# A change to a kernel

A Trainium2 kernel in Tile. Each change is traced through the code before it is run; then its result is given, and at the end why.

## The reference

~~~python
import jax, jax.numpy as jnp
from jax import lax
import numpy as np
D_MODEL = 1024
BATCH = 1
SEQ = 512
DEPTH = 1
GRID_W = 64
EPS = 1e-6
NEG_INF = -1e30
NA_HEADS = 8
NA_HEAD_DIM = 64
NA_WIN_H = 8
NA_WIN_W = 16
NA_QBLOCK_W = 16
NA_BAND_W = NA_QBLOCK_W + NA_WIN_W
NA_WIDTH = NA_HEADS * NA_HEAD_DIM
MLA_HEADS = 8
MLA_QK_NOPE = 64
MLA_QK_ROPE = 32
MLA_V_DIM = 64
MLA_Q_LORA = 256
MLA_KV_LORA = 128
MLA_QBLOCK = 128
MLA_WIDTH = MLA_HEADS * MLA_V_DIM
ROPE_THETA = 10000.0
MIX_WIDTH = NA_WIDTH + MLA_WIDTH
D_IN = 3 * NA_WIDTH + MLA_Q_LORA + MLA_KV_LORA + MLA_QK_ROPE
D_FF = 2816
kernel_name = "hybrid_na_mla_macaron_block"
def rms_norm(x, g):
    xf = x.astype(jnp.float32)
    y = xf * lax.rsqrt(jnp.mean(xf * xf, axis=-1, keepdims=True) + EPS)
    return (y * g.astype(jnp.float32)).astype(x.dtype)
def swiglu(h, w_gu, w_down):
    gate, up = jnp.split(h @ w_gu, 2, axis=-1)
    return (jax.nn.silu(gate) * up) @ w_down
def grid_rope_tables(seq):
    t = jnp.arange(seq)
    row = (t // GRID_W).astype(jnp.float32)
    col = (t % GRID_W).astype(jnp.float32)
    n_freq = MLA_QK_ROPE // 4
    inv_freq = 1.0 / (ROPE_THETA ** (jnp.arange(n_freq, dtype=jnp.float32) / n_freq))
    ang = jnp.concatenate([row[:, None] * inv_freq[None, :], col[:, None] * inv_freq[None, :]], axis=-1)
    return jnp.cos(ang), jnp.sin(ang)
def apply_rope(x, cos, sin):
    xf = x.astype(jnp.float32)
    x1, x2 = jnp.split(xf, 2, axis=-1)
    return jnp.concatenate([x1 * cos - x2 * sin, x2 * cos + x1 * sin], axis=-1).astype(x.dtype)
def neighbourhood_attention(q, k, v, rpb):
    B, S, H, D = q.shape
    R = S // GRID_W
    KH = min(NA_WIN_H, R)
    NCB = GRID_W // NA_QBLOCK_W
    rows = jnp.arange(R)
    row_start = jnp.clip(rows - KH // 2, 0, R - KH)
    key_rows = row_start[:, None] + jnp.arange(KH)
    c0 = jnp.arange(NCB) * NA_QBLOCK_W
    band_start = jnp.clip(c0 - NA_WIN_W // 2, 0, GRID_W - NA_BAND_W)
    key_cols = band_start[:, None] + jnp.arange(NA_BAND_W)
    q_cols = c0[:, None] + jnp.arange(NA_QBLOCK_W)
    win_start = jnp.clip(q_cols - NA_WIN_W // 2, 0, GRID_W - NA_WIN_W)
    kc = key_cols[:, None, :]
    col_mask = (kc >= win_start[..., None]) & (kc < win_start[..., None] + NA_WIN_W)
    row_off = key_rows - rows[:, None] + (NA_WIN_H - 1)
    col_off = jnp.clip(kc - q_cols[:, :, None] + (NA_WIN_W - 1), 0, 2 * NA_WIN_W - 2)
    bias = rpb.astype(jnp.float32)[:, row_off[:, None, None, :, None], col_off[None, :, :, None, :]]
    bias = bias.transpose(1, 2, 0, 3, 4, 5)
    bias = jnp.where(col_mask[:, None, :, None, :], bias, NEG_INF)
    qg = q.reshape(B, R, NCB, NA_QBLOCK_W, H, D)
    ridx = key_rows[:, None, :, None]
    cidx = key_cols[None, :, None, :]
    kg = k.reshape(B, R, GRID_W, H, D)[:, ridx, cidx]
    vg = v.reshape(B, R, GRID_W, H, D)[:, ridx, cidx]
    s = jnp.einsum('brnqhd,brnijhd->brnhqij', qg, kg).astype(jnp.float32) * (D ** -0.5)
    s = s + bias[None]
    sh = s.shape
    p = jax.nn.softmax(s.reshape(sh[:-2] + (sh[-2] * sh[-1],)), axis=-1).reshape(sh)
    o = jnp.einsum('brnhqij,brnijhd->brnqhd', p.astype(v.dtype), vg)
    return o.reshape(B, S, H * D)
def latent_attention(c_q, c_kv, k_rope, q_norm_g, w_uq, kv_norm_g, w_ukv, cos, sin):
    B, S, _ = c_q.shape
    H = MLA_HEADS
    q = (rms_norm(c_q, q_norm_g) @ w_uq).reshape(B, S, H, MLA_QK_NOPE + MLA_QK_ROPE)
    q_nope, q_rot = jnp.split(q, [MLA_QK_NOPE], axis=-1)
    kv = (rms_norm(c_kv, kv_norm_g) @ w_ukv).reshape(B, S, H, MLA_QK_NOPE + MLA_V_DIM)
    k_nope, v = jnp.split(kv, [MLA_QK_NOPE], axis=-1)
    q_rot = apply_rope(q_rot, cos[:, None, :], sin[:, None, :])
    k_rot = apply_rope(k_rope, cos, sin)
    scale = (MLA_QK_NOPE + MLA_QK_ROPE) ** -0.5
    nqb = S // MLA_QBLOCK
    def block(args):
        qn, qr = args
        s = (jnp.einsum('bqhd,bkhd->bhqk', qn, k_nope)
             + jnp.einsum('bqhd,bkd->bhqk', qr, k_rot)).astype(jnp.float32) * scale
        p = jax.nn.softmax(s, axis=-1)
        return jnp.einsum('bhqk,bkhd->bqhd', p.astype(v.dtype), v)
    qn_b = q_nope.reshape(B, nqb, MLA_QBLOCK, H, MLA_QK_NOPE).swapaxes(0, 1)
    qr_b = q_rot.reshape(B, nqb, MLA_QBLOCK, H, MLA_QK_ROPE).swapaxes(0, 1)
    o = lax.map(block, (qn_b, qr_b))
    return o.swapaxes(0, 1).reshape(B, S, H * MLA_V_DIM)
def setup_inputs(seed: int = 0) -> dict:
    key = jax.random.key(seed)
    ks = iter(jax.random.split(key, 32))
    def w(shape, fan_in):
        return jax.random.normal(next(ks), shape, jnp.float32) * (fan_in ** -0.5)
    def gain(n):
        return 1.0 + 0.05 * jax.random.normal(next(ks), (DEPTH, n), jnp.float32)
    L = DEPTH
    return {
        "x": jax.random.normal(next(ks), (BATCH, SEQ, D_MODEL), jnp.float32),
        "ffn1_pre_g": gain(D_MODEL),
        "ffn1_w_gu": w((L, D_MODEL, 2 * D_FF), D_MODEL),
        "ffn1_w_down": w((L, D_FF, D_MODEL), D_FF),
        "ffn1_post_g": gain(D_MODEL),
        "mix_pre_g": gain(D_MODEL),
        "w_in": w((L, D_MODEL, D_IN), D_MODEL),
        "na_rpb": 0.1 * jax.random.normal(next(ks), (L, NA_HEADS, 2 * NA_WIN_H - 1, 2 * NA_WIN_W - 1), jnp.float32),
        "mla_q_norm_g": gain(MLA_Q_LORA),
        "mla_w_uq": w((L, MLA_Q_LORA, MLA_HEADS * (MLA_QK_NOPE + MLA_QK_ROPE)), MLA_Q_LORA),
        "mla_kv_norm_g": gain(MLA_KV_LORA),
        "mla_w_ukv": w((L, MLA_KV_LORA, MLA_HEADS * (MLA_QK_NOPE + MLA_V_DIM)), MLA_KV_LORA),
        "na_out_norm_g": gain(NA_WIDTH),
        "mla_out_norm_g": gain(MLA_WIDTH),
        "w_out": w((L, MIX_WIDTH, D_MODEL), MIX_WIDTH),
        "mix_post_g": gain(D_MODEL),
        "ffn2_pre_g": gain(D_MODEL),
        "ffn2_w_gu": w((L, D_MODEL, 2 * D_FF), D_MODEL),
        "ffn2_w_down": w((L, D_FF, D_MODEL), D_FF),
        "ffn2_post_g": gain(D_MODEL),
    }
def reference(x, ffn1_pre_g, ffn1_w_gu, ffn1_w_down, ffn1_post_g, mix_pre_g, w_in, na_rpb,
              mla_q_norm_g, mla_w_uq, mla_kv_norm_g, mla_w_ukv, na_out_norm_g, mla_out_norm_g,
              w_out, mix_post_g, ffn2_pre_g, ffn2_w_gu, ffn2_w_down, ffn2_post_g):
    B, S, _ = x.shape
    cos, sin = grid_rope_tables(S)
    split_at = [NA_WIDTH, 2 * NA_WIDTH, 3 * NA_WIDTH,
                3 * NA_WIDTH + MLA_Q_LORA, 3 * NA_WIDTH + MLA_Q_LORA + MLA_KV_LORA]
    h = x
    for l in range(DEPTH):
        f = swiglu(rms_norm(h, ffn1_pre_g[l]), ffn1_w_gu[l], ffn1_w_down[l])
        h = h + 0.5 * rms_norm(f, ffn1_post_g[l])
        z = rms_norm(h, mix_pre_g[l]) @ w_in[l]
        q_na, k_na, v_na, c_q, c_kv, k_rope = jnp.split(z, split_at, axis=-1)
        hs = (B, S, NA_HEADS, NA_HEAD_DIM)
        o_na = neighbourhood_attention(q_na.reshape(hs), k_na.reshape(hs), v_na.reshape(hs), na_rpb[l])
        o_mla = latent_attention(c_q, c_kv, k_rope, mla_q_norm_g[l], mla_w_uq[l],
                                 mla_kv_norm_g[l], mla_w_ukv[l], cos, sin)
        mixed = jnp.concatenate([rms_norm(o_na, na_out_norm_g[l]),
                                 rms_norm(o_mla, mla_out_norm_g[l])], axis=-1) @ w_out[l]
        h = h + rms_norm(mixed, mix_post_g[l])
        f = swiglu(rms_norm(h, ffn2_pre_g[l]), ffn2_w_gu[l], ffn2_w_down[l])
        h = h + 0.5 * rms_norm(f, ffn2_post_g[l])
    return h
_drawn_inputs = setup_inputs
def setup_inputs(seed=0):
    import zlib
    import numpy as np
    out = dict(_drawn_inputs(seed))
    spreads = {}
    factors = {'ffn2_post_g': 3.595}
    for name, (base, spread) in spreads.items():
        noise = np.random.default_rng([zlib.crc32(name.encode()), seed]).standard_normal(out[name].shape)
        drawn = base * np.exp(spread * noise) if base else spread * noise
        out[name] = __import__('jax').numpy.asarray(drawn.astype(out[name].dtype))
    for name, factor in factors.items():
        out[name] = (out[name] * factor).astype(out[name].dtype)
    return out
~~~

## The kernel

This version passes the check below. Parts that the changes do not touch are left out, as marked.

~~~python
import math
from bisect import bisect_left, bisect_right
from contextlib import ExitStack
from heapq import heapify, heappop, heappush
import numpy as np
import concourse.bass as bass
import concourse.tile as tile
from concourse import mybir
from concourse._compat import with_exitstack
F32 = mybir.dt.float32
F32R = mybir.dt.float32r
AF = mybir.ActivationFunctionType
ALU = mybir.AluOpType
AX = mybir.AxisListType
P = 128
D = 1024
S = 512
NT = S // P
KD = D // P
FF = 2816
NFC = FF // P
GW = 64
GR = 8
EPS = 1e-6
NH = 8
TAIL = 4
class Ring:
    def __init__(self, items):
        self.items = items
        self.i = 0
    def get(self):
        r = self.items[self.i % len(self.items)]
        self.i += 1
        return r
class Plan:
    ahead, margin = 250, 0
    TAIL = {"ACT": 95, "DVE": 75, "POOL": 45, "PE": 176}
    LAG = {"ACT": 60, "DVE": 50, "POOL": 85, "PE": 120, "SP": 60}
    def __init__(self, tc):
        self.tc, self.ops, self.maps = tc, [], {}
        nc = tc.nc
        self.engines = {"ACT": nc.scalar, "DVE": nc.vector, "POOL": nc.gpsimd, "PE": nc.tensor, "SP": nc.sync}
    def engine(self, name):
        plan = self
        class Engine:
            def __getattr__(self, op):
                return lambda *a, **k: plan.add(name, op, a, k)
        return Engine()
    @staticmethod
    def runs(x):
        name, ap = x.tensor.name, [list(d) for d in x.ap]
        kind = name.rsplit("_", 1)[0]
        if kind in ("h1", "h2", "gd0", "gd1"):
            n = math.prod(c for _, c in ap)
            return [((kind, 0), [(x.offset, x.offset + n)])]
        if kind not in ("m32", "memr", "psum"):
            return []
        pitch, parts = ap[0]
        p0, o = divmod(x.offset, pitch)
        runs = [(o, o + 1)]
        for step, c in sorted(ap[1:], key=lambda d: abs(d[0])):
# ... lines 62 to 67 left out
            else:
                runs = sorted((a + step * i, b + step * i) for i in range(c) for a, b in runs)
        if kind == "psum":
            return [((kind, 0), sorted({(a // 512 * 512, (b + 511) // 512 * 512) for a, b in runs}))]
        halves = [i for i in range(2) if p0 < 64 * i + 64 and p0 + parts > 64 * i]
        return [((kind, i), runs) for i in halves]
    def touch(self, n, key, lo, hi, write, deps):
# ... lines 75 to 80 left out
        for i in range(bisect_left(starts, lo), bisect_left(starts, hi)):
            w, readers = pieces[i]
            if w is not None and w != n:
                deps.add(w)
            if write:
                deps.update(r for r in readers if r != n)
                pieces[i] = (n, ())
            elif not readers or readers[-1] != n:
                pieces[i] = (w, readers + (n,))
    def add(self, eng, op, a, k):
        is_ap = lambda x: hasattr(x, "ap") and hasattr(x, "offset")
        outs = [x for x in (*a[:1], k.get("out"), k.get("accum_out")) if x is not None and is_ap(x)]
        ins = [x for x in (*a[1:], *(v for n, v in k.items() if n not in ("out", "accum_out"))) if is_ap(x)]
        n, deps = len(self.ops), set()
        for x in ins:
            for key, runs in self.runs(x):
                for lo, hi in runs:
                    self.touch(n, key, lo, hi, key[0] == "psum", deps)
        for x in outs:
            for key, runs in self.runs(x):
                for lo, hi in runs:
                    self.touch(n, key, lo, hi, True, deps)
        cols = max(math.prod(c for _, c in list(x.ap)[1:]) for x in outs[:1] + ins)
        kind = lambda x: x.tensor.name.rsplit("_", 1)[0]
        size = math.prod(c for _, c in list(outs[0].ap))
        big = [x for x in ins if math.prod(c for _, c in list(x.ap)[1:]) > 1]
        in_sb = sum(kind(x) != "psum" for x in big)
        tail, lock, dma = self.TAIL.get(eng, 0), False, 0
        if op == "dma_start":
            run = min(list(x.ap)[-1][1] for x in (outs[0], ins[0]))
            dma = 4 * size / (300 if run >= 1024 else 280 if run >= 512 else 230 if run >= 256 else 180 if run >= 128 else 60)
            busy, tail = (330 if eng == "SP" else 400 if eng == "ACT" else 1000), 0
        elif eng == "PE":
            busy = max(109, (cols + 32) / 2.4) * (1 + (op == "matmul" and a[1].dtype == F32))
            tail += cols / 2.4 - busy
        else:
            fix, per = {"ACT": (190, 0.834) if in_sb else (132, 0.872), "DVE": (140, 1.045), "POOL": (90, 1.0)}[eng]
            if ALU.pow in a:
                fix, per = 390, 160
            elif eng == "POOL" and in_sb > 1:
                fix, per = (130, 2.2) if cols > 256 else (300, 1.2)
            fix += 90 * (AF.Exp in a) + 1280 * (cols == 1 and (AF.Exp in a or AF.Silu in a)) + 45 * (op == "scalar_tensor_tensor")
            if k.get("accum_out") is not None:
                fix += 195 if eng == "ACT" else 75
            busy = fix + per * cols - tail
            in_psum = sum(kind(x) == "psum" for x in big + outs)
            lock = in_sb > 1 or in_sb and (eng == "POOL" or not in_psum and eng == "DVE")
        self.ops.append((eng, op, a, k, deps, busy, tail, lock, dma))
    def place(self, prio, back):
        ops, n = self.ops, len(self.ops)
        left, after = self.left[back][:], self.after[back]
# ... lines 132 to 141 left out
        while done < n:
# ... lines 143 to 146 left out
            p, i = ready[e][0]
            if e != "PE" and e != "SP" and soon[e]:
                c = min(((q, s, j) for s, q, j in soon[e] if s < t + max(min(ops[i][5], self.ahead), 0 if e != "POOL" else ops[i][5]/2)), default=(p, 0, i))
                if c[0] < p - self.margin:
                    p, i = c[0], c[2]
# ... lines 152 to 157 left out
            if lk:
                s = max(s, lock)
                lock = s + busy
            if e == "PE" and not back:
                if s > idle + 1900:
                    warm = s + 3400
# ... lines 164 to 168 left out
            if xfer:
# ... lines 170 to 174 left out
                else:
# ... lines 176 to 178 left out
                    if e != "SP":
                        end = min(end, x + 2 * xfer + 500)
                    if e != "POOL":
                        landed = landed[1:] + [end]
                        free["SP"] = max(free["SP"], landed[0], dma - 4000)
# ... lines 184 to 202 left out
        self.after = f, b
# ... lines 204 to 215 left out
def r_(ap):
    return ap.bitcast(F32R)
@with_exitstack
def hybrid_block(ctx, tc, A, out):
    nc = tc.nc
    plan = Plan(tc)
    ACT, DVE, POOL, PE, SP = (plan.engine(e) for e in ("ACT", "DVE", "POOL", "PE", "SP"))
    NCOL, N32 = 53184, 14144
    sb = ctx.enter_context(tc.tile_pool(name="sb", bufs=1))
    pp = ctx.enter_context(tc.tile_pool(name="pp", bufs=1, space=bass.MemoryType.PSUM))
    dp = ctx.enter_context(tc.tile_pool(name="dp", bufs=1, space=bass.MemoryType.DRAM))
    m32 = sb.tile([P, N32], F32, name="m32")
    mem = sb.tile([P, NCOL - N32], F32R, name="memr").bitcast(F32)
    at = [0, 0]
    psum = pp.tile([P, 8 * 512], F32, name="psum")
    h1 = dp.tile([S, D], F32, name="h1")
    h2 = dp.tile([S, D], F32, name="h2")
    gd = [dp.tile([NFC * P, S], F32, name=f"gd{i}") for i in range(2)]
    def bank(i, n=512):
        return psum[:, i * 512 : i * 512 + n]
    def new(n):
        at[0] += n
        assert at[0] <= N32
        return m32[:, at[0] - n : at[0]]
    def newr(n):
        at[1] += n
        assert at[1] <= NCOL - N32
        return mem[:, at[1] - n : at[1]]
    ident = new(P)
    tokt = new(NT * 64).rearrange("p (n c) -> p n c", n=NT)
    gout = new(8)
    ones = new(2)
    ors = [new(8) for _ in range(2)]
    nhalf = new(1)
    zero = new(1)
    stat = Ring([new(8) for _ in range(24)])
    raws = Ring([new(1024) for _ in range(3)])
    his = Ring([newr(1024) for _ in range(4)])
# ... lines 254 to 256 left out
    def cut(n, k, o=0):
        return Ring([scr[:, o + i * n : o + (i + 1) * n] for i in range(k)])
# ... lines 259 to 261 left out
    gbs = Ring([gbuf[:, :1024], gbuf[:, 1024:]])
    hall = new(4096)
    h = [hall[:, n * 1024 : (n + 1) * 1024] for n in range(NT)]
    tbl = h[3][:, 512:]
    mask = h[2][:, 512:768]
    tts = [new(1024)]
    R0 = at[1]
    def reg(o, n):
        assert R0 + o + n <= NCOL - N32
        return mem[:, R0 + o : R0 + o + n]
    xb = [0, 4096]
    def xt(k, t0, t1):
        out = []
        for a in range(2):
            o = a * 2048 + k * 256
            if t1 <= 256 or t0 >= 256:
                out.append(reg(xb[t0 // 256] + o + t0 % 256, t1 - t0))
            else:
                v = reg(xb[0] + o, 256)
                out.append(bass.AP(tensor=v.tensor, offset=v.offset, ap=[v.ap[0], [xb[1] - xb[0], 2], [1, 256]]))
        return out
    DVE.memset(nhalf, -0.5)
    DVE.memset(ones, 1.0)
    DVE.memset(zero, 0.0)
    def load_g(name, n=1024):
        t = gbs.get()
        v = A[name]
        SP.dma_start(t[:, :n], bass.AP(tensor=v.tensor, offset=v.offset, ap=[[0, P], [1, n]]))
        return t
    def split(dst_hi, dst_lo, src, eng=DVE):
        ACT.copy(r_(dst_hi), src)
        eng.tensor_tensor(r_(dst_lo), src, dst_hi, ALU.subtract)
    def fetch(src, n=1024):
        raw = raws.get()[:, :n]
        SP.dma_start(raw, src)
        return raw
    def load_w(src, n=1024, eng=DVE, raw=None, to=None):
        raw = fetch(src, n) if raw is None else raw
        hi, lo = to or (his.get()[:, :n], los.get()[:, :n])
        split(hi, lo, raw, eng)
        return hi, lo
    def mm(ps, a, b, start, stop):
        return PE.matmul(ps, r_(a), r_(b), start=start, stop=stop, skip_group_check=True)
    def mm3(ps, a, b, start, stop):
        mm(ps, a[0], b[0], start, False)
        mm(ps, a[0], b[1], False, False)
        mm(ps, a[1], b[0], False, stop)
    def rstd(ms, st=stat):
        r = st.get()[:, 0:1]
        POOL.tensor_tensor(r, ms, nhalf, ALU.pow)
        return r
    def row_rms(src, scratch, scale, eps, st=stat):
        s = st.get()
        ACT.activation(scratch, src, AF.Square, scale=scale, accum_out=s[:, 0:1])
        DVE.tensor_scalar(s[:, 1:2], s[:, 0:1], eps, None, ALU.add)
        return rstd(s[:, 1:2], st)
    def norm(n, g, t=None, sq=None, st=stat):
        t = tmps.get() if t is None else t
        r = row_rms(h[n], t if sq is None else sq, 1.0 / 32, EPS, st)
        DVE.scalar_tensor_tensor(t, h[n], r, g, ALU.mult, ALU.mult)
        return t
    def put_xT(n, t, banks, raw=None):
        for hf in range(2):
            b = bank(banks[hf])
            for k in range(4):
                kk = hf * 4 + k
                PE.transpose(b[:, k * P : (k + 1) * P], t[:, kk * P : (kk + 1) * P], ident)
            bv = b.rearrange("p (k t) -> p k t", k=4)
            d = [
# ... lines 331 to 338 left out
    def ffn(w_gu, w_dn, gpost, on_tile, L, first, resid, mid_tile=None, rs=None):
# ... lines 340 to 342 left out
        def load_gu(c):
            for u in range(2):
                i = 2 * c + u
                hi, lo = load_w(w_gu[i], **L["own"].get(i, {}))
                ws[c, u] = (hi.rearrange("p (k j) -> p k j", k=KD), lo.rearrange("p (k j) -> p k j", k=KD))
        def gate_up(cs, spans, nxt):
            pb = {(c, u): bank((4 + 2 * c + u) % 8) for c in cs for u in range(2)}
            for i, (t0, t1) in enumerate(spans):
                for c in cs:
                    order = [(k, u) for u in range(2) for k in range(KD)]
                    for k, u in sorted(order) if c in by_k else order:
                        wh, wl = ws[c, u]
                        mm3(pb[c, u][:, t0:t1], (wh[:, k, :], wl[:, k, :]), xt(k, t0, t1),
                            k == 0 and i == 0, k == KD - 1 and i == len(spans) - 1)
            nxt()
            for c in cs:
# ... lines 359 to 362 left out
                else:
                    DVE.tensor_tensor(sil, pb[c, 0], rs, ALU.mult)
                    ACT.activation(sil, sil, AF.Silu)
                    DVE.tensor_tensor(sil, sil, rs, ALU.mult)
                DVE.tensor_tensor(g, pb[c, 1], sil, ALU.mult)
                SP.dma_start(gdr[c], g)
        sums, sets = L["sums"], L["sets"]
# ... lines 370 to 372 left out
        A_ = {}
        def operands(c):
# ... lines 375 to 385 left out
            lo = lambda i, j: m[:, 3584 + 512 * i : 3584 + 512 * j]
            eng = DVE if c < direct + 2 else POOL
            eng.tensor_tensor(S1, a21, a22, ALU.add)
            split(hi(0, 2), lo(0, 2), rg)
            eng.tensor_tensor(S2, S1, a11, ALU.subtract)
# ... lines 391 to 397 left out
        def winograd(c):
            b0 = (4 * c) % 8
            al, be, ga, de = (bank(b0 + i) for i in range(4))
            l, r = slice(0, 256), slice(256, 512)
            B = L["B"]
            def prod(ps, i, b):
                ah, al_ = A_[c][i]
                bh, bl = (v.rearrange("p (k t) -> p k t", k=4) for v in B[b])
                for k in range(4):
                    ks = slice(k * P, k * P + P)
                    mm3(ps, (ah[:, ks], al_[:, ks]), (bh[:, k, :], bl[:, k, :]), k == 0, k == 3)
# ... lines 409 to 418 left out
            G, U = gates.get(), ups.get()
# ... lines 420 to 422 left out
            ACT.copy(p1, al[:, l])
            DVE.tensor_tensor(pair(G[:, l], u2), two(be), twice(p1), ALU.add)
            DVE.tensor_tensor(two(u34), two(ga), twice(u2), ALU.add)
            ACT.activation(G[:, l], G[:, l], AF.Silu)
            DVE.tensor_tensor(ga[:, r], ga[:, r], u34[:, l], ALU.add)
            DVE.tensor_tensor(de, de, u34, ALU.add)
            ACT.activation(G[:, r], de[:, r], AF.Silu)
            swap = lambda x: bass.AP(tensor=x.tensor, offset=x.offset + 256, ap=[x.ap[0], [-256, 2], [1, 256]])
            up = psum[:, (b0 + 2) * 512 + 256 : (b0 + 3) * 512 + 256]
            DVE.tensor_tensor(swap(U), two(up), swap(G), ALU.mult)
            SP.dma_start(gdr[c], U)
        def after(c):
            if 0 < c < direct - 1:
                load_gu(c + 1)
            for f in steps.get(c, ()):
                f()
            if c == direct - 1:
                operands(direct)
# ... lines 441 to 459 left out
        def load_gT(c):
            raw = half_g.get()
            SP.dma_start(raw, gdr[c])
            m = slots[c]
            gT[c] = (m[:, :512], m[:, 512:])
            split(m[:, :512], m[:, 512:], raw)
        half_g = Ring([gbuf[:, 1024:1536], gbuf[:, 1536:], tts[0][:, :512], tts[0][:, 512:]])
        def down(c, n, w, first, last, hfs=(0, 1)):
            t = slice(n * P, (n + 1) * P)
            for (a, b) in ((0, 0), (0, 1), (1, 0)):
                for hf in hfs:
                    mm(bank(2 * n + hf), gT[c][a][:, t], w[b][:, hf * 512 : hf * 512 + 512],
                       first and a + b == 0, last and a == 1)
        g = load_g(gpost)
# ... lines 474 to 493 left out
        for n in range(NT):
            s = stat.get()
            t = ts.get()
            for hf in range(2):
# ... lines 498 to 500 left out
                if hf == 0 and mid_tile:
                    mid_tile(n)
                f = bank(2 * n + hf)
                ACT.activation(sqs.get(), f, AF.Square, scale=1.0 / 16, accum_out=s[:, hf : hf + 1])
                if hf:
                    DVE.tensor_scalar(s[:, 2:3], s[:, 0:1], s[:, 1:2], 4 * EPS, ALU.add, ALU.add)
                DVE.tensor_tensor(t[:, c], f, g[:, c], ALU.mult)
            r = rstd(s[:, 2:3])
            for hf in range(2):
                c = slice(hf * 512, hf * 512 + 512)
                DVE.scalar_tensor_tensor(h[n][:, c], t[:, c], r, h[n][:, c], ALU.mult, ALU.add)
            on_tile(n, t)
    def wino_steps(x, B, like):
        at = {"11": (0, 0), "21": (1, 0), "22": (1, 1), "T1": (0, 0), "T2": (1, 1), "T3": (0, 1), "T4": (1, 0)}
        def put(name):
            return lambda: split(like(B[name][0]), like(B[name][1]), x(*at[name]))
        def less(eng, a, b, out):
            return lambda: eng.tensor_tensor(x(*out), x(*a), x(*b), ALU.subtract)
        sums = {
            "T1": less(DVE, (0, 1), (0, 0), (0, 0)), "T3": less(DVE, (1, 1), (0, 1), (0, 1)),
            "T2": less(DVE, (1, 1), (0, 0), (1, 1)), "T4": less(DVE, (1, 0), (1, 1), (1, 0)),
        }
        return put, sums
    def tok_rows(v, n):
        return bass.AP(tensor=v.tensor, offset=v.offset + n * 16 * D, ap=[[D, 16], [GW * D, GR], [1, D]])
    def load_bias(i):
        v = A["rpb"]
        for c in range(16):
            src = bass.AP(tensor=v.tensor, offset=v.offset + i * 15 * 256 + 8 + c, ap=[[256, GR], [64, 32], [1, 32]])
            SP.dma_start(tts[i][GR * c : GR * c + GR, :], src)
    xall = big[:, 1024:5120].rearrange("p (k t) -> p k t", k=KD)
    xraw = [xall[:, k, :] for k in range(KD)]
    rs, one, gcol = gbuf[:, :512], tts[0][:, :P], tts[0][:, P : P + KD]
    wraw = [raws.get() for _ in range(3)] + [gbuf[:, :1024]]
    DVE.memset(one, 1.0)
    for _ in range(11):
        PE.matmul(bank(3, P), one, one, start=True, stop=True, skip_group_check=True)
    ws1 = {}
    for c in range(2):
        for u in range(2):
            ws1[c, u] = [x.get().rearrange("p (k j) -> p k j", k=KD) for x in (his, los)]
    def two(c, x, k0, k1):
        v, w = x[2 * c], x[2 * c + 1]
        return bass.AP(tensor=v.tensor, offset=v.offset + k0 * P,
                       ap=[v.ap[0], [w.offset - v.offset, 2], [1, (k1 - k0) * P]])
    def load_wx(c, k0, k1, eng=SP):
        eng.dma_start(two(c, wraw, k0, k1), A["ffn1_w_gu"][2 * c : 2 * c + 2].rearrange("u p c -> p u c")[:, :, k0 * P : k1 * P])
    def split_wx(c, k0, k1, eng=ACT):
        hi, lo, src = (two(c, x, k0, k1) for x in (his.items, los.items, wraw))
        if eng is ACT:
            ACT.copy(r_(hi), src)
        else:
            DVE.tensor_copy(r_(hi), src)
        DVE.tensor_tensor(r_(lo), src, hi, ALU.subtract)
    def load_xT(k0, k1):
        SP.dma_start(xall[:, k0:k1, :], A["xT"][k0:k1].rearrange("k p t -> p k t"))
    def split_xT(k):
        hi, lo = (
            bass.AP(tensor=v.tensor, offset=v.offset, ap=[v.ap[0], [xb[1] - xb[0], 2], [1, 256]])
            for v in (reg(xb[0] + a * 2048 + k * 256, 256) for a in range(2))
        )
        src = xraw[k].rearrange("p (a t) -> p a t", a=2)
        ACT.activation(r_(hi), src, AF.Copy, scale=gcol[:, k : k + 1])
        DVE.scalar_tensor_tensor(r_(lo), src, gcol[:, k : k + 1], hi, ALU.mult, ALU.subtract)
    ACT.dma_start(gcol, A["ffn1_pre_g"])
    load_wx(0, 0, 1)
    load_xT(0, 1)
    ACT.activation(stat.get()[:, 0:1], zero, AF.Silu)
    load_wx(1, 0, 2)
    load_wx(0, 1, 2)
    load_xT(1, 2)
    load_wx(0, 2, 4)
    load_xT(2, 4)
    load_wx(1, 2, 4)
    load_wx(0, 4, KD)
    load_xT(4, 6)
    load_wx(1, 4, KD)
    load_xT(6, 8)
    split_wx(0, 0, 1, DVE)
    split_xT(0)
    split_wx(1, 0, 2)
    split_wx(0, 1, 2)
    split_xT(1)
    for k in (2, 4, 6):
        for c in range(2):
            if k < 6:
                split_wx(c, k, 4 if k < 4 else KD)
        split_xT(k)
        split_xT(k + 1)
    SP.dma_start(ident, A["ident"])
    for n in range(NT):
        SP.dma_start(h[n], tok_rows(A["x"], n))
    for n in range(NT):
        r = row_rms(h[n], psum[:, :1024], 1.0 / 32, EPS)
        dg = gbuf[:, 512 + n * P : 512 + (n + 1) * P]
        DVE.tensor_scalar_mul(dg, ident, r)
        PE.matmul(bank(3)[:, n * P : (n + 1) * P], one, dg, start=n == 0, stop=n == NT - 1, skip_group_check=True)
    ACT.copy(rs, bank(3))
    gm, mixt = [], {}
    wv = []
    def load_wv():
        gm.append(load_g("mix_pre_g"))
        for u in range(4):
            o = 18432 + 2048 * u
            wv.append(load_w(A["w_v"][u], to=(reg(o, 1024), reg(o + 1024, 1024))))
    def mix_xT(n):
        put_xT(n, mixt[n], (2 * n, 2 * n + 1))
    def mid1(n):
        if n == 0:
            load_wv()
            load_bias(0)
        if n > 1:
            mix_xT(n - 2)
    def after1(n, t):
        mixt[n] = t
        SP.dma_start(h1[n * P : (n + 1) * P, :], h[n])
        mixt[n] = norm(n, gm[0], mixt[n], psum[:, 2 * n * 512 : (2 * n + 2) * 512])
    def pairs(spots):
        return {k: (reg(a, 1024), reg(b, 1024)) for k, (a, b) in spots.items()}
    his_los = mem[:, :7168]
    B1 = pairs({k: (8192 + 2048 * i, 9216 + 2048 * i) for i, k in enumerate(("11", "21", "22", "T1", "T2", "T3", "T4"))})
    def scale(k):
        return lambda: DVE.scalar_tensor_tensor(xraw[k], xraw[k], gcol[:, k : k + 1], rs, ALU.mult, ALU.mult)
    put, sums = wino_steps(lambda i, j: xall[:, 4 * i : 4 * i + 4, 256 * j : 256 * j + 256], B1,
                           lambda v: v.rearrange("p (k t) -> p k t", k=4))
    steps1 = {
        2: [scale(k) for k in range(8)] + [put("11")],
        3: [sums["T1"], put("21"), put("22"), sums["T3"]],
        4: [sums["T2"], put("T1"), put("T3"), sums["T4"]], 5: [put("T2"), put("T4")],
    }
    L1 = {
        "tmp": Ring([h[0], h[1]]), "sums": (hall[:, :2048], hall[:, 2048:]),
        "sets": (reg(22528, 7168), reg(0, 7168), his_los), "B": B1, "steps": steps1, "direct": 6,
        "own": {4 + u: {"to": (reg(22528 + 2048 * u, 1024), reg(23552 + 2048 * u, 1024))} for u in range(2)},
        "order": lambda c: 1 if c < 8 else (c + 1) % 2,
        "slots": [1024 * i for i in range(7)] + [8192 + 1024 * i for i in range(6)]
        + [26624 + 1024 * i for i in range(4)] + [7168] + [14336 + 1024 * i for i in range(4)],
        "last_w": (26624, 27648),
    }
    ffn(A["ffn1_w_gu"], A["ffn1_w_down"], "ffn1_post_g", after1, L1, ws1, lambda n: tok_rows(A["x"], n), mid1, rs)
    scb, trb, pob, prb = Ring((0, 1)), Ring((2, 3)), Ring((4, 5)), Ring((6, 7))
    def nb():
        return prb.get()
    V = reg(8192, 4096).rearrange("p (n c) -> p n c", n=NT)
    def put_v(V, n, ps):
        v = V[:, n, :]
        f = lambda o, s: bass.AP(tensor=v.tensor, offset=v.offset + o, ap=[v.ap[0], [256, 4], [s, 2], [1, 64]])
        split(f(0, 192), f(64, 64), ps.rearrange("p (j e d) -> p j e d", j=4, e=2))
    half = cut(256, 6)
    tts.append(scr[:, 1536:2560])
    for n in range(NT):
        ps = bank(2 * n)
        for k in range(KD):
            w = [a.rearrange("p (k c) -> p k c", k=2)[:, k % 2, :] for a in wv[k // 2]]
            mm3(ps, xt(k, n * P, (n + 1) * P), w, k == 0, k == KD - 1)
        put_v(V, n, ps)
        if n < 2:
            mix_xT(n + 2)
    SP.dma_start(mask, A["mask"])
    SP.dma_start(gout, A["g_o"])
    qk = {}
    def qk_pair(j):
        m = reg(15360 + 3200 * (j % 2), 3200)
        t4 = [m[:, 1152 + i * 512 : 1664 + i * 512] for i in range(4)]
        qk[j] = [(m[:, 0:576], t4[0], t4[1]), (m[:, 576:1152], t4[2], t4[3])]
        for u in range(2):
            wh, wl = (a.rearrange("p (k c) -> p k c", k=KD) for a in load_w(A["w_qk"][2 * j + u]))
            ps = bank(nb())
            for k in range(KD):
                mm3(ps, (wh[:, k, :], wl[:, k, :]), xt(k, 0, S), k == 0, k == KD - 1)
            for e in range(2):
                q, kh, kl = qk[j][e]
                src = ps[e * 64 : e * 64 + 64, :]
                a, b = e * 64, 64 - e * 64
                if u == 0:
                    ACT.activation(r_(q[a : a + 64, :S]), src, AF.Copy, scale=-0.125)
                    DVE.scalar_tensor_tensor(r_(q[b : b + 64, :S]), src, -0.125, q[a : a + 64, :S], ALU.mult, ALU.subtract)
                    DVE.tensor_copy(r_(q[:, S:]), q[:, 0:64])
                else:
                    ACT.copy(r_(kh[a : a + 64]), src)
                    DVE.tensor_tensor(r_(kl[a : a + 64]), src, kh[a : a + 64], ALU.subtract)
                    ACT.copy(r_(kh[b : b + 64]), src)
                    POOL.tensor_copy(r_(kl[b : b + 64]), kl[a : a + 64])
    oT = {}
    oA = reg(26624, 4096)
    Q_AT = (7168, 5120, 18432, 19456, 20480, 12288, 13312, 25600)
    W_AT = ((4096, 4608, 6144, 6656), (7168, 7680, 21504, 22016), (18432, 18944, 22528, 23040), (23552, 24064, 15872, 17920))
    sqs = [h[0][:, 512:], tts[0][:, :512]]
    def put_o(j, ps, c0=0):
# ... lines 690 to 693 left out
        ACT.activation(r_(hi), ps, AF.Copy, scale=gout[:, j : j + 1])
        DVE.scalar_tensor_tensor(r_(lo), ps, gout[:, j : j + 1], hi, ALU.mult, ALU.subtract)
        acc = sqs[g][:, c0 : c0 + w]
        def square(o):
            if g:
                POOL.tensor_tensor(o, ps, ps, ALU.mult)
            else:
                ACT.activation(o, ps, AF.Square)
        if j % 4 == 0:
            square(acc)
# ... lines 704 to 706 left out
        if j % 4 < 3:
            POOL.tensor_tensor(acc, acc, sq, ALU.add)
    def o_rstd(g, ns):
        b = bank(trb.get(), 8)
        w = 2 * len(ns)
        for i, v in enumerate((sqs[g], sqr)):
            for n, t in enumerate(ns):
                PE.matmul(b[:, 2 * n : 2 * n + 2], v[:, t * P : (t + 1) * P], ones, start=i + n == 0,
                          stop=i == 1, skip_group_check=True)
        s = stat.get()[:, :w]
        DVE.tensor_scalar(s, b[:, :w], 1.0 / 512, EPS, ALU.mult, ALU.add)
        r = ors[g][:, 2 * ns[0] : 2 * ns[0] + w]
        POOL.tensor_tensor(r, s, nhalf.to_broadcast([P, w]), ALU.pow)
        return ors[g][:, ::2]
    def by_column(l, k, o, outs):
        DVE.reciprocal(l[:, :k], l[:, :k])
        v = bass.AP(tensor=l.tensor, offset=l.offset, ap=[l.ap[0], [1, k], [0, 64]])
        POOL.tensor_copy(o.rearrange("p (k c) -> p k c", k=k), v)
        for n, out in enumerate(outs):
            PE.transpose(out, o[:, n * P : (n + 1) * P], ident)
    def na_bias(hd):
        tt = tts[hd // 4].rearrange("p (r j c) -> p r j c", r=GR, j=4)[:, :, hd % 4, :]
        tm = tmr.get()
        rev = tt[:, ::-1, ::-1].rearrange("p r c -> p c r")
        f = lambda x: x.rearrange("p (c r) -> p c r", r=GR)
        z = zero.to_broadcast([P, 16, GR])
        POOL.tensor_tensor(f(tm[:, :256]), f(mask), rev, ALU.subtract)
        for p, o in ((slice(0, 64), 0), (slice(64, P), 16)):
            POOL.tensor_tensor(f(tm[p, 256:]), z[p], rev[p, o : o + 16, :], ALU.subtract)
        return tm
    tmr = Ring([gbuf[:, 384 * i : 384 * i + 384] for i in range(3)])
    tms = {}
    def na_pair(j):
        po = [bank(pob.get()) for _ in range(2)]
        heads = qk[j]
        l = stat.get()
        ov = h[1][:, 512:]
        for e in range(2):
# ... lines 745 to 752 left out
            for n in range(NT):
                qn = q[:, 64 + n * P : 64 + (n + 1) * P]
                ps = bank(scb.get(), 256)
                s = stat.get()
                mn = s[:, 0:1]
                if n < 3:
# ... lines 759 to 761 left out
                    DVE.tensor_tensor_reduce(out=sc, in0=ps, in1=tm[:, :256], scale=1.0, scalar=3.0e38,
                                             op0=ALU.add, op1=ALU.min, accum_out=mn)
                else:
                    for i, k in enumerate((kh, kl)):
# ... lines 766 to 768 left out
                    for p, o in ((slice(0, 64), P), (slice(64, P), 0)):
                        DVE.tensor_tensor_reduce(out=sc[p], in0=ps[p, o : o + P], in1=tm[p, 256:], scale=1.0,
                                                 scalar=3.0e38, op0=ALU.add, op1=ALU.min, accum_out=mn[p])
                ACT.activation(sc, sc, AF.Exp, bias=mn, scale=-1.0, accum_out=l[:, 2 * n + e : 2 * n + e + 1])
                L = sc.shape[-1]
                bt = bank(trb.get(), L)
                for i in range(L // P):
                    PE.transpose(bt[:, i * P : (i + 1) * P], sc[:, i * P : (i + 1) * P], ident)
                c = 64 + 256 * n
                if n < 3:
# ... lines 779 to 782 left out
            if e:
                o, r = gbuf[:, 1152:1664], bank(trb.get())
                v = r[:, 448:]
                v = bass.AP(tensor=v.tensor, offset=v.offset, ap=[v.ap[0], [-448, 2], [1, 64]])
# ... lines 787 to 795 left out
            ACT.copy(ov[a : a + 64], po[e][b : b + 64])
            DVE.tensor_tensor(ov[a : a + 64], po[e][a : a + 64], ov[a : a + 64], ALU.add)
        DVE.tensor_tensor(o, ov, o, ALU.mult)
        put_o(j, o)
    pts = Ring([reg(21760, 1792), reg(23552, 1792)])
# ... lines 801 to 817 left out
        SP.dma_start(t, bass.AP(tensor=v.tensor, offset=v.offset + o, ap=[[0, P], [1, t.shape[-1]]]))
    cb = [t[:, :512] for t in h]
    wc = [load_w(A["w_c"][u], 832) for u in range(4)]
    for n in range(NT):
        ps = bank(nb(), 416)
        for k in range(KD):
            w = [a.rearrange("p (k c) -> p k c", k=2)[:, k % 2, :] for a in wc[k // 2]]
            mm3(ps, xt(k, n * P, (n + 1) * P), w, k == 0, k == KD - 1)
        s = stat.get()
        ACT.activation(cb[n][:, :256], ps[:, :256], AF.Square, scale=1.0 / 16, accum_out=s[:, 0:1])
        ACT.activation(cb[n][:, 256:384], ps[:, 256:384], AF.Square, accum_out=s[:, 1:2])
        DVE.tensor_scalar(s[:, 2:3], s[:, 0:1], EPS, None, ALU.add)
        DVE.tensor_scalar(s[:, 3:4], s[:, 1:2], 1.0 / 128, EPS, ALU.mult, ALU.add)
        r = stat.get()
        POOL.tensor_tensor(r[:, 0:2], s[:, 2:4], nhalf.to_broadcast([P, 2]), ALU.pow)
        r1, r2 = r[:, 0:1], r[:, 1:2]
        c = cb[n]
        DVE.scalar_tensor_tensor(c[:, 0:256], ps[:, 0:256], r1, gc[0], ALU.mult, ALU.mult)
        DVE.scalar_tensor_tensor(c[:, 256:384], ps[:, 256:384], r2, gc[1], ALU.mult, ALU.mult)
        tk = tokt[:, n, :]
        DVE.tensor_tensor(c[:, 384:416], ps[:, 384:416], tk[:, 0:32], ALU.mult)
        v = ps[:, 400:416]
        v = bass.AP(tensor=v.tensor, offset=v.offset, ap=[v.ap[0], [-16, 2], [1, 16]])
        DVE.tensor_tensor(c[:, 416:448].rearrange("p (a c) -> p a c", a=2), v,
                          tk[:, 32:64].rearrange("p (a c) -> p a c", a=2), ALU.mult)
        v = [bass.AP(tensor=x.tensor, offset=x.offset, ap=[x.ap[0], [0, 2], [1, 32]])
             for x in (c[:, 384:416], c[:, 416:448])]
        DVE.tensor_tensor(c[:, 448:512].rearrange("p (a c) -> p a c", a=2), v[0], v[1], ALU.add)
    prep = Ring(list(range(6)))
    cT = reg(14336, 4096).rearrange("p (a b t) -> p a b t", a=2, b=4)
    cTh = [cT[:, 0, i, :] for i in range(4)]
    cTl = [cT[:, 1, i, :] for i in range(4)]
    for n in range(NT):
        b = bank(nb())
        for i in range(4):
            PE.transpose(b[:, i * P : (i + 1) * P], cb[n][:, i * P : (i + 1) * P], ident)
        t = slice(n * P, (n + 1) * P)
        split(cT[:, 0, :, t], cT[:, 1, :, t], b.rearrange("p (b t) -> p b t", b=4))
# ... lines 856 to 862 left out
    for n in range(NT):
        ps = bank(prep.get())
        t = slice(n * P, (n + 1) * P)
        mm3(ps, (cTh[2][:, t], cTl[2][:, t]), wv, True, True)
        put_v(V2, n, ps)
    Q = {}
    wq = {}
    def q_weights(u):
        raw = raws.get()
        to, src = raw.rearrange("p (i c) -> p i c", i=8), A["w_uq"][u].rearrange("p (i c) -> p i c", i=8)
        for o, c0, c1 in ((0, 0, 96), (96, 80, 96), (112, 64, 80)):
            SP.dma_start(to[:, :, o : o + c1 - c0], src[:, :, c0:c1])
        wq[u] = [x.rearrange("p (k h c) -> p k h c", k=2, h=4) for x in load_w(None, raw=raw)]
    def q_head(hd):
        hi, lo = wq[hd // 4]
        i = hd % 4
        ps = bank(prep.get())
        for k in range(2):
            mm3(ps, (hi[:, k, i, :], lo[:, k, i, :]), (cTh[k], cTl[k]), k == 0, k == 1)
        q = reg(Q_AT[hd], 1024)
        Q[hd] = (q[:, :512], q[:, 512:])
        DVE.tensor_tensor(ps, ps, tbl, ALU.mult)
        split(q[:, :512], q[:, 512:], ps)
    q_weights(0)
# ... lines 887 to 894 left out
    def rope_rows(hd):
        k = cT[64:128, :, 3, :]
        d = kbuf[hd][0][64:128, :]
        step = kbuf[hd][1].offset - kbuf[hd][0].offset
        o = r_(bass.AP(tensor=d.tensor, offset=d.offset, ap=[d.ap[0], [step, 2], [1, 512]]))
        POOL.dma_start(o, r_(k))
    def k_pair(j):
        ps = bank(prep.get())
        w = [a[:, j * P : (j + 1) * P] for a in wk]
        mm3(ps, w, (cTh[2], cTl[2]), True, True)
        for e in range(2):
            hd = 2 * j + e
            kh, kl = kbuf[hd]
            split(kh[0:64], kl[0:64], ps[e * 64 : e * 64 + 64, :])
    def mla_pair(j, hf):
        po = bank(pob.get())
        c0 = hf * 256
        o = osr.get()
        l = stat.get()
        for e in range(2):
            hd = 2 * j + e
# ... lines 916 to 919 left out
            for n in (2 * hf, 2 * hf + 1):
                t = slice(n * P, (n + 1) * P)
                ps = bank(scb.get())
                mm3(ps, (qh[:, t], ql[:, t]), kt, True, True)
                s = stat.get()
                DVE.tensor_reduce(s[:, 0:1], ps, AX.X, ALU.min)
                sc = half.get()
                i = 2 * (n % 2) + e
                ACT.activation(sc, ps, AF.Exp, bias=s[:, 0:1], scale=-1.0, accum_out=l[:, i : i + 1])
                bt = bank(trb.get())
                for m in range(NT):
                    PE.transpose(bt[:, m * P : (m + 1) * P], sc[:, m * P : (m + 1) * P], ident)
                t = slice(n % 2 * P, (n % 2 + 1) * P)
                split(ph[:, :, t], pl[:, :, t], bt.rearrange("p (m t) -> p m t", m=NT))
# ... lines 934 to 939 left out
            ACT.copy(o[a : a + 64], pe[b : b + 64])
            DVE.tensor_tensor(o[a : a + 64], pe[a : a + 64], o[a : a + 64], ALU.add)
        r = rowb.get()
        by_column(l, 4, tts[0][:, 512:768], [r[:, :P], r[:, P:]])
        DVE.tensor_tensor(o, r, o, ALU.mult)
        put_o(4 + j, o, c0)
    scb, trb, pob, prb = Ring((0, 1)), Ring((2, 3)), Ring((4,)), Ring((5, 6))
    rowb = Ring([bank(7)[:, :256], bank(7)[:, 256:]])
    pts = Ring([reg(8192, 2048), reg(10240, 2048)])
    half, osr = cut(512, 4), cut(256, 2, 2048)
    def w_out_a(n, hf):
        t, c = slice(n * P, (n + 1) * P), slice(hf * 512, hf * 512 + 512)
        ps = bank(nb())
        for j in range(4):
            oh, ol = oT[j]
            mm3(ps, (oh[:, t], ol[:, t]), (wa[j][0][:, c], wa[j][1][:, c]), j == 0, j == 3)
        ACT.activation(h[n][:, c], ps, AF.Copy, scale=rA[:, n : n + 1])
    def w_b(j):
        to = [reg(o, 512) for o in W_AT[j]]
        step = [b - a for a, b in zip(W_AT[j][::2], W_AT[j][1::2])]
        raw = fetch(A["w_out"][4 + j]).rearrange("p (a c) -> p a c", a=2)
        hi, lo = (bass.AP(tensor=x.tensor, offset=x.offset, ap=[x.ap[0], [d, 2], [1, 512]])
                  for x, d in zip(to[::2], step))
        split(hi, lo, raw, POOL)
        return to[:2], to[2:]
    def w_out_b(n, b0, hr):
        t = slice(n * P, (n + 1) * P)
        mx = h[n]
        SP.dma_start(hr, h1[n * P : (n + 1) * P, :])
        ps = psum[:, b0 * 512 : b0 * 512 + 1024]
        for j in range(4):
            oh, ol = oT[4 + j]
            for hf in range(2):
                c = slice(hf * 512, hf * 512 + 512)
                mm3(ps[:, c], (oh[:, t], ol[:, t]), (wb[j][0][hf], wb[j][1][hf]), j == 0, j == 3)
        DVE.scalar_tensor_tensor(mx, ps, rB[:, n : n + 1], mx, ALU.mult, ALU.add)
        sq = reg(14336, 1)
        sq = r_(bass.AP(tensor=sq.tensor, offset=sq.offset, ap=[sq.ap[0], [2048, 2], [1, 512]]))
        r = row_rms(mx.rearrange("p (a c) -> p a c", a=2), sq, 1.0 / 32, EPS, bst)
        DVE.tensor_tensor(mx, mx, gp, ALU.mult)
        DVE.scalar_tensor_tensor(mx, mx, r, hr, ALU.mult, ALU.add)
        SP.dma_start(h2[n * P : (n + 1) * P, :], mx)
        r = row_rms(mx.rearrange("p (a c) -> p a c", a=2), sq, 1.0 / 32, EPS, bst)
        DVE.scalar_tensor_tensor(hr, mx, r, gn, ALU.mult, ALU.mult)
        put_xT(n, hr, (2, 3), mx)
    for hd in range(1, NH - 1):
# ... lines 986 to 988 left out
    rope_rows(NH - 1)
    wa = [load_w(A["w_out"][j], eng=POOL) for j in range(4)]
    gp, gn = load_g("mix_post_g"), load_g("ffn2_pre_g")
    wb = [w_b(0)]
# ... lines 993 to 1011 left out
    def after2(n, t):
        for hf in range(2):
            c = slice(hf * 512, hf * 512 + 512)
            SP.dma_start(tok_rows(out, n)[:, :, c], h[n][:, c])
    B2 = pairs({"11": (xb[0], xb[0] + 2048), "21": (xb[0] + 1024, xb[0] + 3072), "22": (xb[1] + 1024, xb[1] + 3072)}
               | {k: (4096 + 2048 * i, 5120 + 2048 * i) for i, k in enumerate(("T1", "T2", "T3", "T4"))})
    h4 = hall.rearrange("p (n k t) -> p n k t", n=NT, k=KD)
    put, sums = wino_steps(lambda i, j: h4[:, 2 * j : 2 * j + 2, 4 * i : 4 * i + 4, :], B2,
                           lambda v: v.rearrange("p (k n t) -> p n k t", k=4, n=2))
    steps2 = {1: [sums["T1"], sums["T3"], sums["T2"], put("T1"), sums["T4"]], 2: [put("T2"), put("T3"), put("T4")]}
    L2 = {
        "tmp": cut(1024, 3), "sums": (hall[:, :2048], gbuf),
        "sets": (reg(12288, 7168), reg(19456, 7168), his_los), "B": B2, "steps": steps2, "direct": 3,
        "own": {4: {"to": (reg(20480, 1024), reg(24576, 1024)), "eng": POOL}},
        "order": lambda c: c % 2,
        "slots": [19456 + 1024 * i for i in range(7)] + [4096 + 1024 * i for i in range(15)],
# ... lines 1028 to 1031 left out
def _tables():
# ... lines 1033 to 1049 left out
    f = lambda a: np.ascontiguousarray(a, dtype=np.float32)
    return {"ident": f(np.eye(P)), "tbl": f(tbl), "tokt": f(tok.reshape(P, NT * 64)), "mask": f(m)}
def _layout(inputs):
    a = {k: np.asarray(v) for k, v in inputs.items()}
    x = a["x"].reshape(GR, GW, KD, P)
    d = {"x": a["x"].reshape(S, D), "xT": x.transpose(2, 3, 1, 0).reshape(KD, P, S)}
    for n in ("ffn1", "ffn2"):
        w = a[n + "_w_gu"].reshape(KD, P, 2, NFC, P)
        d[n + "_w_gu"] = w.transpose(3, 2, 1, 0, 4).reshape(2 * NFC, P, 1024)
        d[n + "_w_down"] = a[n + "_w_down"].reshape(FF, D)
    for n in ("ffn1_pre_g", "ffn1_post_g", "mix_pre_g", "mix_post_g", "ffn2_pre_g", "ffn2_post_g"):
        d[n] = a[n].reshape(1, D)
    d["ffn1_pre_g"] = a["ffn1_pre_g"].reshape(KD, P).T
    w = a["w_in"].reshape(KD, P, 1952)
    qk = w[:, :, :1024].reshape(KD, P, 2, 4, P)
    d["w_qk"] = qk.transpose(3, 2, 1, 0, 4).reshape(8, P, 1024)
    d["w_v"] = w[:, :, 1024:1536].reshape(4, 2, P, 512).transpose(0, 2, 1, 3).reshape(4, P, 1024)
# ... lines 1067 to 1077 left out
def kernel(**inputs):
# ... lines 1079 to 1082 left out
    for name, a in _layout(inputs).items():
        arrays["in_" + name] = a
        aps[name] = nc.dram_tensor("in_" + name, a.shape, mybir.dt.from_np(a.dtype), kind="ExternalInput").ap()
    out = nc.dram_tensor("out_0", (S, D), F32, kind="ExternalOutput").ap()
    with tile.TileContext(nc, schedule_with_timeline_sim=True) as tc:
        hybrid_block(tc, aps, out)
    r = run_bass_kernel_spmd(nc, [arrays], core_ids=[0])
    return np.asarray(r.results[0]["out_0"]).reshape(1, S, D)
~~~

## The check

Each version is built for the chip and then run in the instruction-level simulator with its race detector on. The run must end, and the outputs must be finite and agree with the reference within bounds. A version can fail by a data race, a semaphore race, a deadlock, NaN or inf, wrong values, a read of memory that it has not written, or a refusal by the build. The simulator fills memory that was never written with NaN and refuses most reads of bytes that still belong to an earlier tile. Tile gives a tile its slot at its first write; tiles of one tag take their slots in the order in which the code first writes them, while other ready work may be reordered; a deadlock over slots is found when the kernel is built.

## Change 1, to the kernel above

~~~diff
--- before.py
+++ after.py
@@ -588,12 +588,20 @@
         split_xT(k)
         split_xT(k + 1)
     SP.dma_start(ident, A["ident"])
+    for k in range(KD):
+        o = h[2 + k % 2][:, k // 2 % 2 * 512 : k // 2 % 2 * 512 + 512]
+        ACT.activation(o, xraw[k], AF.Square)
+        if k:
+            POOL.tensor_tensor(h[2][:, :512], h[2][:, :512], o, ALU.add)
     for n in range(NT):
-        SP.dma_start(h[n], tok_rows(A["x"], n))
+        PE.matmul(bank(3)[:, 2 * n : 2 * n + 2], h[2][:, n * P : (n + 1) * P], ones, start=n == 0, stop=True,
+                  skip_group_check=True)
+    s = stat.get()
+    DVE.tensor_scalar(s[:, 0:4], bank(3)[:, 0:8:2], 1.0 / D, EPS, ALU.mult, ALU.add)
+    POOL.tensor_tensor(s[:, 4:8], s[:, 0:4], nhalf.to_broadcast([P, 4]), ALU.pow)
     for n in range(NT):
-        r = row_rms(h[n], psum[:, :1024], 1.0 / 32, EPS)
         dg = gbuf[:, 512 + n * P : 512 + (n + 1) * P]
-        DVE.tensor_scalar_mul(dg, ident, r)
+        DVE.tensor_scalar_mul(dg, ident, s[:, 4 + n : 5 + n])
         PE.matmul(bank(3)[:, n * P : (n + 1) * P], one, dg, start=n == 0, stop=n == NT - 1, skip_group_check=True)
     ACT.copy(rs, bank(3))
     gm, mixt = [], {}
~~~

### Trace

1. Hunk contents, in order.
 - New loop over `k` in 0..7: `o` is a 512-column half of `h[2]` or `h[3]` (m32). ACT squares `xraw[k]` into `o`, and for `k > 0` POOL adds `o` into `h[2][:, :512]`.
 - The loads `SP.dma_start(h[n], tok_rows(A["x"], n))` go. In their place, four matmuls against `ones` write bank 3, columns 0..7, two per token tile.
 - New `s = stat.get()`. DVE forms mean plus EPS in `s[:, 0:4]`, and POOL raises it to -0.5 in `s[:, 4:8]`.
 - `row_rms(h[n], psum[:, :1024], ...)` goes. `dg` now takes its scalar from `s[:, 4 + n : 5 + n]`.

2. Source data. `xraw[k]` is `xall[:, k, :]`, filled by `load_xT(k0, k1)` from `in_xT`, which `_layout` prints as `x.transpose(2, 3, 1, 0).reshape(KD, P, S)`. Partition p of block k is feature 128k+p, and the free index is token t = column*8 + row. All eight blocks are covered by the calls (0,1), (1,2), (2,4), (4,6), (6,8). The in-place `scale(k)` that multiplies xraw sits in `steps1[2]`, later in program order, so raw x is squared here. The sum of squares over all features needs each of the eight k once.

3. The `o` index by hand, with `h[2 + k % 2]` and column half `k // 2 % 2`.
 - k=0: h[2], half 0, which is the accumulator itself. It receives x0² with no add.
 - k=1: h[3], half 0. Accumulator = x0²+x1².
 - k=2: h[2], half 1. Accumulator = x0²+x1²+x2².
 - k=3: h[3], half 1. Accumulator = x0²+...+x3².
 - k=4: h[2], and 4 // 2 % 2 = 2 % 2 = 0, so half 0. This is the accumulator again.
 - k=5: h[3], half 0. k=6: h[2], half 1. k=7: h[3], half 1.

4. Question: does k=4 destroy the running sum? `ACT.activation(o, xraw[k], AF.Square)` with `o = h[2][:, 0:512]` writes x4² over x0²+...+x3². Then `if k:` holds, and `POOL.tensor_tensor(h[2][:, :512], h[2][:, :512], o, ALU.add)` has both inputs and the output on the same columns, giving 2·x4². The final sum is 2x4² + x5² + x6² + x7². Blocks 0 to 3 are lost and block 4 counts twice. Nothing later puts them back, because the next reader is the matmul over `h[2][:, n * P : (n + 1) * P]`.

5. Could reordering save the sum, for instance by running the k=4 square first? In `add`, outs go through `touch(..., True, deps)`, which adds the last writer and the readers, so the k=4 square follows the k=3 add, and the k=4 add follows that square. Tile tracks the same hazards on the m32 tile. The loss holds on every legal schedule, and being ordered, it is not a race.

6. Size of the error. x is drawn standard normal, so each block adds about 128 to a token's sum. The correct sum is near 1024 and the computed one near 2·128 + 3·128 = 640. The mean square falls to about 0.625, so the rstd rises by about 1/sqrt(0.625) = 1.26, with a spread between tokens because one block has double weight.

7. Does a later normalisation cancel it? `rs` feeds both routes of the first FFN. The direct chunks compute `pb[c, 0] * rs`, then Silu, then `* rs`, then times `pb[c, 1]`. The Winograd chunks take `xraw` scaled by `gcol` and `rs`. A per-token factor on the up branch is removed by the post norm, but the factor inside Silu is not. Near zero Silu(g) is about g/2 + g²/4, so a factor 1.26 raises the even part against the odd part by about 26 percent. With gate values of order one, the direction of the hidden vector turns by roughly 0.1 radian. The normalised f is therefore off by about a tenth, and h by about 5 percent of a unit in most elements.

8. Carry to the output. h after the first FFN feeds the mixer and the second FFN, whose post gain is multiplied by 3.595, so the perturbed direction is carried at several percent into the result. The check's bounds are not printed. The kernel splits operands into hi and lo and runs three products for most matmuls, which keeps the passing version far closer than that. A miss of several percent on all tokens is hard to fit inside any reasonable bound.

9. Bank 3 and the ones matmuls. n=0 writes columns 0:2 with `start=True`, while n=1..3 write 2:4, 4:6 and 6:8 with `start=False`. The Trainium skill's PSUM page says a first-flag matmul clears the written-bits over the whole 2 KiB bank on the quadrants written, and a matmul without it overwrites where the bit is clear. Columns 2..7 are therefore overwritten and the warm-up residue at columns 0..127 is not added. Operands `h[2]` and `ones` are both F32 in SBUF, with 128 rows contracted and M=128. Legal, and each token's sum lands on its own partition.

10. The read and reuse of bank 3. DVE reads `bank(3)[:, 0:8:2]`, four columns written by the four matmuls. The next writer, `PE.matmul(bank(3)[:, n * P ...], one, dg, start=n == 0, ...)`, consumes `dg`, which needs `s[:, 4 + n]`, hence the DVE read. The data chain alone orders these accesses, so no bank conflict arises.

11. POOL operands. `s`, `nhalf.to_broadcast([P, 4])`, `h[2]` and `o` are all SBUF; none is PSUM. The pow form with a broadcast exponent has the shape used in `o_rstd`. `s` has 8 columns from `new(8)`, and indices 4..7 fit. `s[:, 0:4]` is written before it is read.

12. Removed loads of h. Who fills h before the residual add? `ffn` is given `lambda n: tok_rows(A["x"], n)` as `resid`. The line that uses it is left out, so it cannot be checked in print. `L1` already uses h[0] and h[1] as `tmp` and hall as `sums`, which would overwrite any x held there. The earlier loads therefore cannot have supplied the residual, and their removal starves no printed reader.

13. Other reads. `h[2]` and `h[3]` halves are written by ACT before POOL reads them. `mask` and `tbl` alias the upper halves of h[2] and h[3], but `mask` is loaded after the first FFN and the printed readers of `tbl` come later still. `dg` still lies in gbuf 512..1023, over `wraw[3]`, with the same readers before it. There is no unwritten read, and no new allocation, so no space question.

14. Non-finite values: the truncated sum is still positive, about 640, and EPS is added, so the power is finite.

15. Weighing. The overwritten accumulator at k=4 is certain on every schedule and raises no error by itself. The run should build, end and give finite numbers, with the first FFN scaled by an rstd about 26 percent too large inside Silu. The forecast is wrong values; the only doubt is the width of the unseen bounds.

Verdict before the run: it gives wrong values (chance of passing: 4 in 100).

### Result

The version gave wrong values.

~~~text
output 0 (1, 512, 1024): relative error 4.620e-02 (under 2e-2 is asked for); farthest at (0, 408, 558): 4.320675849914551 for 3.703144073486328
~~~

## Trying a fix

Step 4 found this fault. The relative error 4.620e-02 against the 2e-2 bound is the carried effect of the wrong `rs` for every token. `h[2 + k % 2]` with half `k // 2 % 2` makes `o` the accumulator again at k=4, so only the scratch index needs mending.

~~~diff
--- before.py
+++ after.py
@@ -590,5 +590,6 @@
     SP.dma_start(ident, A["ident"])
     for k in range(KD):
-        o = h[2 + k % 2][:, k // 2 % 2 * 512 : k // 2 % 2 * 512 + 512]
+        i = 1 + (k - 1) % 3 if k else 0
+        o = hall[:, 2048 + i * 512 : 2560 + i * 512]
         ACT.activation(o, xraw[k], AF.Square)
         if k:
~~~

The index `i` runs 0, 1, 2, 3, 1, 2, 3, 1, so only k=0 writes `h[2][:, :512]` directly and the adds supply the other seven blocks once each. All four slots stay inside `hall[:, 2048:4096]`, with no new space. Reuse of a scratch half waits for its earlier add through tracked dependencies. The remaining risk is a hidden fault, such as the left-out residual load or bank 3 written-bits; both look sound, so a pass is likely. Chance of passing: 93 in 100.

The patched version passed the check.

The pass confirms that the new `i` cures the sum and that the removed loads of `h[n]` and the bank 3 matmuls hold in the simulator; the patched version was not run on a chip. All of the change stays but the column index of `o`. With three scratch halves beside the accumulator, the square at k=4 waits for the add at k=1, a wait that reuse needs. No other printed place shows the slip.

## Why change 1 failed

The rule comes from the code's own index arithmetic: columns that hold a running sum must not return as a scratch slot after the first trip. Before the change no sum was carried between trips here, since `row_rms` took each token tile's whole sum through `accum_out`. The overwrite is ordered program behaviour, so a chip would compute the same wrong sum (not run).

The trace in hindsight. Step 4 decided it, and step 5 rightly showed that no legal order saves the sum. Steps 7 and 8 rested on estimates and on an unprinted bound; the message settles the bound and bears out the "several percent", while the "roughly 0.1 radian" stays an estimate. Step 12 rested on the left-out use of `resid`. The patched version also lacks the removed loads of `h[n]` and passed, so that doubt closes, as do those over the bank 3 matmuls, the Pool operands and the `dg` lines, which the repair leaves as they were, as far as the simulator goes.

To carry over. When scratch slots rotate beside a running sum in the same buffer, write out the slot for every trip and check that none after the first returns to the accumulator's columns.
